# A change to a kernel

A Trainium2 kernel in raw Bass. Each change is traced through the code before it is run; then its result is given, and at the end why.

## The inputs

From the reference program:

~~~python
D_MODEL = 1024
BATCH = 1
SEQ = 256
DEPTH = 2
PLE_DIM = 256
NORM_EPS = 1e-6
MASK_VALUE = -1e30
SWA_Q_HEADS = 8
SWA_KV_HEADS = 2
SWA_HEAD_DIM = 64
SWA_WINDOW = 128
ROT_DIM = SWA_HEAD_DIM // 4
ROPE_THETA = 500000.0
GLA_HEADS = 4
GLA_DK = 64
GLA_DV = 128
GLA_GATE_RANK = 16
GLA_GATE_NORM = 16.0
GLA_CHUNK = 64
GDN_HEADS = 4
GDN_DK = 128
GDN_DV = 128
GDN_CONV = 4
GDN_CHUNK = 64
N_BRANCH = 3
N_GROUPS = 4
EXPERTS_PER_GROUP = 8
N_EXPERTS = N_GROUPS * EXPERTS_PER_GROUP
EXPERT_FF = 512
TOP_K = 2
MOE_BLOCK = 128
SWA_Q = SWA_Q_HEADS * SWA_HEAD_DIM
SWA_KV = SWA_KV_HEADS * SWA_HEAD_DIM
GLA_K = GLA_HEADS * GLA_DK
GLA_V = GLA_HEADS * GLA_DV
GDN_K = GDN_HEADS * GDN_DK
GDN_V = GDN_HEADS * GDN_DV
GDN_QKV = 2 * GDN_K + GDN_V
IN_SPLITS = (SWA_Q, SWA_KV, SWA_KV,
             GLA_K, GLA_K, GLA_V, GLA_GATE_RANK, GLA_V,
             GDN_QKV, GDN_HEADS, GDN_HEADS, GDN_V,
             N_BRANCH * D_MODEL)
IN_DIM = sum(IN_SPLITS)
~~~

The reference program's inputs, by name, type and shape:

~~~text
x: float32 [1, 256, 1024]
p: float32 [2, 1, 256, 256]
positions: int32 [1, 256]
attn_norm: float32 [2, 1024]
w_in: float32 [2, 1024, 7448]
q_norm: float32 [2, 64]
k_norm: float32 [2, 64]
sinks: float32 [2, 8]
gla_wa2: float32 [2, 16, 256]
gla_ba: float32 [2, 256]
gla_norm: float32 [2, 128]
gdn_conv: float32 [2, 4, 1536]
gdn_a_log: float32 [2, 4]
gdn_dt_bias: float32 [2, 4]
gdn_norm: float32 [2, 128]
w_br_a: float32 [2, 512, 1024]
w_br_b: float32 [2, 512, 1024]
w_br_c: float32 [2, 512, 1024]
w_o: float32 [2, 1024, 1024]
ffn_norm: float32 [2, 1024]
w_coarse: float32 [2, 1024, 4]
b_coarse: float32 [2, 4]
w_fine: float32 [2, 1024, 32]
b_fine: float32 [2, 32]
w_gate_e: float32 [2, 32, 1024, 512]
w_up_e: float32 [2, 32, 1024, 512]
w_down_e: float32 [2, 32, 512, 1024]
ple_norm: float32 [2, 1024]
w_ple_gate: float32 [2, 1024, 1024]
w_ple: float32 [2, 256, 1024]
~~~

## The kernel

This version passes the check below. Parts that the changes do not touch are left out, as marked.

~~~python
from contextlib import ExitStack
import numpy as np
import concourse.bass as bass
from concourse import mybir
F32 = mybir.dt.float32
I32 = mybir.dt.int32
ALU = mybir.AluOpType
ACT = mybir.ActivationFunctionType
AX = mybir.AxisListType
P = 128
D = 1024
SEQ = 256
T = SEQ // P
KT = D // P
EPS = 1e-6
# ... lines 16 to 18 left out
ROT = HD_A // 4
HALF = ROT // 2
H = 4
DK_B = 64
CHUNK = 64
RANK = 16
E = 32
GROUPS = 4
PER_GROUP = E // GROUPS
FF = 512
FT = FF // P
CAP = 32
TILES = P // CAP
FIRST_PASS = E // TILES
OVERFLOW = 16
UNITS = E + OVERFLOW
CHUNKS = 12
PIECE = 2048
CHUNK_N = TILES * PIECE
RING = 4
RING_LAST = (3, 0, 1)
FIRST_PAIRS = FIRST_PASS // 2
# ... lines 41 to 46 stand in the diff
    ("w_in", C_CQKV, 512), ("w_in", C_CQKV + 512, 512), ("w_in", C_CQKV + 1024, 512),
    ("w_in", C_BETA, 520), ("w_in", C_BV + 256, 272), ("w_in", C_BR, 512),
    ("w_in", C_AK, 512), ("w_in", C_BK, 512), ("w_in", C_AQ, 512),
    ("w_in", C_GATE + 2048, 512), ("w_br_c", 0, 1024), ("w_in", C_GATE + 2560, 512),
    ("w_in", C_GATE + 1024, 512), ("w_br_b", 0, 1024), ("w_in", C_GATE + 1536, 512),
    ("w_in", C_GATE, 512), ("w_br_a", 0, 1024), ("w_in", C_GATE + 512, 512),
    ("w_o", 0, 512), ("w_o", 512, 512), ("w_router", 0, 36),
]
(J_CQ, J_CK, J_CV, J_CG, J_BVT, J_BR, J_AKV, J_BK, J_AQ, J_GC0, J_WC, J_GC1, J_GB0, J_WB, J_GB1,
 J_GA0, J_WA, J_GA1, J_WO0, J_WO1, J_ROUTER) = range(21)
NS = len(STATIC)
_s = np.arange(P)[:, None]
_c = np.arange(P)[None, :]
_same = _s // CHUNK == _c // CHUNK
BASE = 8
LEVELS = (8, 16, 32)
FIRST_TABLES = ("ident", "eps", "eps4", "one")
EXPERT_TABLES = ("ones", "before", "place", "iota32", "desc32", "desc4")
def _tables():
    t = {}
    t["ident"] = _s == _c
    t["causal"] = (_s <= _c) & _same
# ... lines 69 to 87 left out
    t["eps"] = np.full((P, 1), EPS)
    t["eps4"] = np.full((P, 1), 4 * EPS)
    t["one"] = np.ones((P, 1))
    at, off, parts = {}, 0, []
    for name, a in sorted(t.items(), key=lambda item: (item[0] not in FIRST_TABLES, item[0] not in EXPERT_TABLES)):
        at[name] = (off, a.shape[1])
# ... lines 94 to 107 left out
COLS = {"attn_norm": KT, "ffn_norm": KT, "ple_norm": KT, "conv": 48}
# ... lines 109 to 115 left out
        self.sem, self.per = sem, per
    def at(self, layer, k):
        return layer * self.per + k
# ... lines 119 to 121 left out
def _build(nc, a, ctx):
    L_N = a["x_layers"]
    def sb(name, shape, dt=F32):
        return ctx.enter_context(nc.sbuf_tensor(name, shape, dt))
    def signal(name, per=1):
        return Signal(ctx.enter_context(nc.semaphore(name)), per)
    ring = sb("ring", [P, 3, SLOT])
    tab = sb("tab", [P, max(TABLES.shape[1], KEPT_N + T * D)])
# ... lines 130 to 134 left out
    x = sb("x", [P, T, D])
    h = sb("h", [P, T, D])
    hT = sb("hT", [P, KT, SEQ])
# ... lines 138 to 141 left out
    ps = ctx.enter_context(nc.psum_tensor("ps", [P, 8, 512], F32))
# ... lines 143 to 169 left out
    causal, after = table("causal"), table("after")
# ... lines 171 to 215 left out
    mergedT = bt.rearrange("p t n -> p (t n)").rearrange("p (k n) -> p k n", k=KT)
# ... lines 217 to 226 left out
        flat, at = (work, i * CHUNK_N) if i < 3 else (ring_flat, 0)
        return [flat[:, at + j * PIECE:at + (j + 1) * PIECE] for j in range(TILES)]
    def whole_pieces(i):
        flat, at = (work, i * CHUNK_N) if i < 3 else (ring_flat, 0)
# ... lines 231 to 235 left out
    w_pg = work[:, 2 * CHUNK_N:3 * CHUNK_N].rearrange("p (k n) -> p k n", k=KT)
    w_ple = ring_flat[:, 2 * SLOT + KT * 36:2 * SLOT + KT * 36 + 2 * D].rearrange("p (k n) -> p k n", k=2)
    units_at = ring_flat[:, 2 * SLOT + KT * 36:2 * SLOT + KT * 36 + 4 * OVERFLOW * E]
    M = Arena(work[:, 3 * CHUNK_N:])
    sel = M.take(T, TILES, CAP)
    selw = M.take(T, TILES, CAP)
    xgT = M.take(KT, P)
# ... lines 243 to 245 left out
    selwT = M.take(SEQ)
# ... lines 247 to 250 left out
    Q = Arena(ring_flat[:, 2 * SLOT + KT * 36 + 2 * D:])
# ... lines 252 to 272 left out
    ye, yg = units_at[:, 0:D], units_at[:, D:2 * D]
# ... lines 274 to 276 left out
        if j == 0:
            return hT_flat[:, b * 512:(b + 1) * 512]
        if j == 1:
            return early_places[1 + b // 2][:, b % 2 * 512:(b % 2 + 1) * 512]
        return weight_block(i, j, b)
    pinT = sb("pinT", [P, 2, SEQ])
    pw = tab[:, KEPT_N:KEPT_N + T * D].rearrange("p (t n) -> p t n", t=T)
    gtmp = sig_act.rearrange("p (t n) -> p t n", t=T)
    tbl = sb("tbl", [1, L_N * 64], I32)
    base_f = sb("base_f", [P, 1])
    so = [0]
    def sm(*dims):
        n = int(np.prod(dims))
        v = small[:, so[0]:so[0] + n]
        so[0] += n
        assert so[0] <= 512
        if len(dims) == 2:
            return v.rearrange("p (a b) -> p a b", a=dims[0])
        if len(dims) == 3:
            return v.rearrange("p (a b c) -> p a b c", a=dims[0], b=dims[1])
        return v
    warm = sm(2)
# ... lines 299 to 304 stand in the diff
    gabs = sm(T, H)
    nea = sm(H)
    expG = sm(T, 4, H)
    negG = sm(T, H)
    betaG = sm(T, H)
    ssq = sm(T, 8)
    decB = sm(2, T, 2)
    ssa = sm(T, 10)
    mx = sm(T, HEADS_A)
    den = sm(T, HEADS_A)
    esink = sm(T, HEADS_A)
    ra = [sm(T, 10, HALF) for _ in range(1)][0]
    inv_freq = sb("inv_freq", [P, HALF])
    rope_flat = rope_rows[:, 0:ROPE_N]
    so2 = rope_flat.rearrange("p (a r) -> p a r", a=3).rearrange("p a (t r) -> p a t r", t=T).rearrange(
        "p a t (h n) -> p a t h n", n=HALF)
    sso = sm(2, T, H)
    rmso = sm(2, T, H)
    gmx = sm(T)
    top8 = sm(T, 8)
    two_at = sm(T, 2)
    top8_at = sb("top8_at", [P, T, 8], mybir.dt.uint32)
    gsum = sm(T)
    e2 = sm(T)
    w1 = sm(T)
    w2 = sm(T)
    pk = sm(T)
    s_tab0 = signal("first_tables_loaded")
    s_tab = signal("expert_tables_loaded")
    s_att = signal("attention_tables_loaded")
    s_wple = signal("ple_weight_loaded")
    s_x0 = signal("x_loaded")
    s_posi = signal("positions_loaded")
    s_par = signal("params_loaded", 7)
    s_par_used = signal("params_used")
    s_pin = signal("ple_input_loaded")
    s_slot = [signal(f"slot{i}_loaded") for i in range(3)]
    s_ex = [signal(f"expert_class{i}_loaded", 3) for i in range(RING)]
    s_ex0 = signal("early_half_loaded")
    s_ex5 = signal("down_half_ahead_loaded")
    s_ex11 = signal("last_quarter_loaded")
    s_pgw = [signal(f"ple_gate_half{i}_loaded") for i in range(2)]
    s_static_used = signal("static_chunk_used", NS)
    s_trig = signal("trig_args_ready")
# ... lines 349 to 355 stand in the diff
    s_conv_y = signal("conv_out_ready", 3)
    s_conv_e = signal("conv_exp_ready", 3)
    s_conv_s = signal("conv_silu_ready", 3)
    s_ct_p = signal("conv_transposed", 3)
    s_ct = signal("ct_ready", 3)
    s_pj_dve = signal("output_gate_taken", 2)
    s_pj_act = signal("projection_taken", 4)
    s_gexp = signal("gate_tanh_ready", 2)
    s_nsq = signal("head_squares_ready")
    s_nr = signal("head_norms_ready")
    s_small_p = signal("small_column_parts", 2)
    s_small = signal("beta_parts_taken")
    s_beta_p = signal("beta_summed")
    s_beta_e = signal("beta_exp_ready", 3)
    s_g = signal("g_ready", 4)
    s_G_p = signal("G_summed")
    s_G = signal("G_exps_ready", 2)
    s_Gr_p = signal("G_rows_ready", T)
    s_dm = signal("decay_args_ready", T)
    s_dec = signal("decay_ready", T)
    s_kqn = signal("k_q_normed")
# ... lines 377 to 433 left out
    s_x = signal("x_updated", 3 * T)
# ... lines 435 to 437 left out
    s_pos_p = signal("positions_summed")
    s_tbl = signal("rounds_planned")
    s_units = signal("overflow_units_planned")
    s_init = signal("first_scatter_zeroed")
    s_sums0 = signal("moe_sums_zeroed")
    s_sel0 = signal("first_selection_ready")
    s_ga0 = signal("first_gathered")
    s_sel = signal("selection_ready")
    s_selw = signal("weighted_selection_ready")
    s_ga = signal("gathered")
    s_xg = signal("gathered_taken")
    s_ex_used = signal("expert_chunk_used", CHUNKS)
    s_sig = signal("silu_tanh_ready")
    s_act = signal("act_ready")
    s_swT_p = signal("weighted_selection_transposed")
    s_swT = signal("weighted_selection_taken")
    s_hg_p = signal("act_transposed")
    s_hg = signal("act_taken")
    s_ye = signal("expert_out_taken")
    s_scat = signal("scattered")
    s_part = signal("moe_sums_but_last", T)
# ... lines 459 to 466 stand in the diff
    s_pw_p = signal("ple_products", 4)
    s_pw = signal("ple_products_taken", 4)
    s_pg_p = signal("ple_gate_products", 4)
    s_pg_e = signal("ple_gate_tanhs", 4)
    s_pg = signal("ple_added", 4)
    s_out = signal("out_stored")
    BEFORE, PAIRS_AT, LAST, NEXT_TO_LAST = UNITS, UNITS + 1, UNITS + 2, UNITS + 3
    def plan(eng, L, at, lo, hi):
        return eng.value_load(tbl[0:1, bass.ds(L * 64 + at, 1)], min_val=lo, max_val=hi)
    block = ctx.enter_context(nc.Block())
    def slot_view(j):
        name, c0, n = STATIC[j]
        kt = {"w_br_a": 4, "w_br_b": 4, "w_br_c": 4}.get(name, KT)
        return ring[:, j % 3, 0:kt * n].rearrange("p (k n) -> p k n", k=kt)
    def chunk_used(L, j):
        return L * NS + j + 1
    def slot_loaded(L, j):
        return 16 * (L * len(range(j % 3, NS, 3)) + j // 3 + 1)
    @block.sync
    def _(sp):
        sp.dma_start(posi[:, :], a["positions"].rearrange("(t p) -> p t", p=P),
# ... lines 488 to 490 left out
        w_gate = a["w_gate_e"].rearrange("l e (p k) n -> (l e) p (k n)", k=KT)
        w_up = a["w_up_e"].rearrange("l e (p k) n -> (l e) p (k n)", k=KT)
# ... lines 493 to 495 left out
        for L in range(L_N):
# ... lines 497 to 506 left out
            def load_static(j):
                name, c0, n = STATIC[j]
                kt = slot_view(j).shape[1]
                src = one(a[name], L)[:, :, c0:c0 + n]
# ... lines 511 to 519 left out
            for j in range(NS):
                if L and j == J_CV:
                    load_params()
                    sp.wait_ge(s_pg_p.sem, s_pg_p.at(L - 1, 4))
# ... lines 524 to 527 left out
            def chunk_rows(n, expert, c0, c1):
                matrix = (w_gate, w_up, w_down)[n % 6 // 2]
                c = n % 2 * PIECE
                return one(matrix, expert)[:, :, c + c0:c + c1].rearrange("l p n -> (l p) n")
# ... lines 532 to 553 left out
            for place, (j, c0, c1) in zip(early_places, early_from):
                sp.dma_start(place, chunk_rows(1, first[0][j], c0, c1)).then_inc(s_ex0.sem, 16)
# ... lines 556 to 583 left out
            for n in range(6, CHUNKS - 1):
                sp.wait_ge(s_ex_used.sem, CHUNKS * last + (n - 2))
                load_expert_chunk(n, experts, slot=RING_LAST[n % 3])
                if n == 6:
                    for i in range(2):
                        sp.dma_start(w_pg[:, 4 * i:4 * i + 4, :],
                                     one(a["w_ple_gate"], L).rearrange("l (p k) n -> (l p) k n", k=KT)
# ... lines 591 to 593 left out
            for k, sem in enumerate((s_ex[(CHUNKS - 1) % RING], s_ex11)):
                for j in range(TILES):
                    sp.dma_start(pieces[j][:, k * D:(k + 1) * D],
                                 chunk_rows(CHUNKS - 1, experts[j], k * D, (k + 1) * D)).then_inc(sem.sem, 16)
        for t in range(T):
            sp.wait_ge(s_pg.sem, 4 * L_N + 3 + t)
# ... lines 600 to 602 left out
    def _(pool):
# ... lines 604 to 606 left out
        for L in range(L_N):
            pool.wait_ge(s_pg.sem, s_pg.at(L, 4))
            pool.dma_start(tab[:, KEPT_N:TABLES.shape[1]], a["tables"][:, KEPT_N:]).then_inc(s_att.sem, 16)
            pool.wait_ge(s_att.sem, 16 * (L + 1))
            for l, b in enumerate(LEVELS):
# ... lines 612 to 622 left out
            pool.memset(selwT, 0.0).then_inc(s_init.sem, 1)
    @block.tensor
    def _(pe):
        mm = nc.tensor.matmul
        tr = nc.tensor.transpose
        pe.sem_inc(s_swT_p.sem, 1)
        pe.sem_inc(s_ga.sem, 1)
        pe.wait_ge(s_tab0.sem, 16)
        for L in range(L_N):
            def h_block(t, k):
                return h[:, t, k * P:(k + 1) * P]
            def x_block(t, k):
                return x[:, t, k:D:KT]
            def transpose_tile(n, block, t):
                for q in range(2):
                    for k in range(4):
                        last = tr(ps[:, 4 + 2 * t + q, k * P:(k + 1) * P], block(t, 4 * q + k), ident)
                    last.then_inc(s_hTp.sem, 1)
            def token_major(j, t, bank, c0, n, at=0, halfway=lambda: None):
                w = slot_view(j)
                for k in range(w.shape[1]):
                    if 2 * k == w.shape[1]:
                        halfway()
                    last = mm(ps[:, bank, at:at + n], hT[:, k, t * P:(t + 1) * P], w[:, k, c0:c0 + n],
                              start=(k == 0), stop=(k == w.shape[1] - 1))
# ... lines 648 to 655 stand in the diff
                need(J_CQ + g)
                w = slot_view(J_CQ + g)
                if g == 2:
                    pe.wait_ge(s_conv_y.sem, s_conv_y.at(L, 1))
                for m in range(4):
                    b = (0 if g % 2 == 0 else 6) + m // 2
                    for k in range(KT):
                        last = mm(ps[:, b, (m % 2) * SEQ:(m % 2 + 1) * SEQ], w[:, k, m * P:(m + 1) * P],
                                  hT[:, k, :], start=(k == 0), stop=(k == KT - 1))
                last.then_inc(s_static_used.sem, 1)
            def conv_transposes(g):
                pe.wait_ge(s_conv_s.sem, s_conv_s.at(L, g + 1))
                if g:
                    pe.wait_ge(s_ct.sem, s_ct.at(L, g))
                for t in range(T):
                    for m in range(4):
                        last = tr(ps[:, 2 + t, m * P:(m + 1) * P], conv_y[:, m, t * P:(t + 1) * P], ident)
                last.then_inc(s_ct_p.sem, 1)
            channel_group(0)
            channel_group(1)
            conv_transposes(0)
# ... lines 677 to 680 left out
            def small_columns(j, bank, c0):
                w = slot_view(j)
                for k in range(2):
                    for q in range(4):
                        last = mm(ps[32 * q:32 * (q + 1), bank, 0:SEQ], w[:, 2 * q + k, c0:c0 + 32],
# ... lines 686 to 713 left out
            for t in range(T):
                for i, m in enumerate((causal, after, table("chunk0"), table("chunk1"))):
# ... lines 716 to 724 left out
            def c_transposes(i, src, b, ready):
                ready()
# ... lines 727 to 827 left out
            def scan(n, meanwhile=lambda: None):
# ... lines 829 to 836 left out
                if n:
                    for hh in range(H):
                        mm(ps[r:r + CHUNK, 2 + t, hh * P:(hh + 1) * P], qdT_c[:, hh, t * P + r:t * P + r + CHUNK],
                           Sc[:, hh, :], start=(hh == 0), stop=(hh == H - 1), skip_group_check=True)
# ... lines 841 to 847 left out
                if r:
                    for half in range(2):
                        o = CHUNK * half
                        for hh in range(H):
                            last = mm(ps[o:o + CHUNK, 2 + t, hh * P:(hh + 1) * P], attG[:, t, hh, o:o + CHUNK],
                                      vnew[:, t, hh * P:(hh + 1) * P],
                                      start=(t == 0 and half == 0 and hh == 0), stop=(hh == H - 1), skip_group_check=True)
# ... lines 855 to 880 left out
            for i, src in enumerate((qe, ke)):
# ... lines 882 to 901 left out
            for t in range(T):
                pe.wait_ge(s_ab.sem, s_ab.at(L, 2))
                for half in range(2):
# ... lines 905 to 908 left out
                    for hh in range(H):
                        last = mm(out[:, hh * P:(hh + 1) * P], attB[:, t, hh, r:r + CHUNK],
                                  bt[:, t, 512 + hh * P:512 + (hh + 1) * P], start=(hh == 0), stop=(n == 0),
                                  skip_group_check=True)
                    if n:
                        for g in range(2):
                            last = mm(out[:, g * 256:(g + 1) * 256], qeT[:, g, t * P + r:t * P + r + CHUNK],
                                      Sb[:, n - 1, g, :], start=False, stop=(g == 1), skip_group_check=True)
# ... lines 917 to 923 left out
            def gate_product(j, i, between={}):
                w = slot_view(j)
                for b in range(2):
                    c0 = (2 * i + b) * P
                    for k in range(KT):
                        if (b, k) in between:
                            between[b, k]()
                        last = mm(ps[:, i, b * SEQ:(b + 1) * SEQ], w[:, k, c0:c0 + P], hT[:, k, :],
                                  start=(k == 0), stop=(k == KT - 1))
# ... lines 933 to 941 left out
            def branch_product(i, half, jg):
                w = slot_view(jg + 1)
                for b in range(2):
                    c0 = (4 * half + 2 * i + b) * P
                    for k in range(4):
                        last = mm(ps[:, 2 + i, b * SEQ:(b + 1) * SEQ], w[:, k, c0:c0 + P], yT[:, k, :],
# ... lines 948 to 1015 left out
            def wo_product(t, f, bank, ks):
                w = slot_view(J_WO0 + f)
                for k in ks:
                    last = mm(ps[:, bank, :], mergedT[:, k, t * P:(t + 1) * P], w[:, k, :],
                              start=(k == 0), stop=(k == KT - 1))
                return last
            for ready, ks in ((10, range(4)), (11, range(4, 6)), (12, range(6, KT))):
                pe.wait_ge(s_mg.sem, s_mg.at(L, ready))
                for f in range(2):
                    last = wo_product(0, f, 4 + f, ks)
                    if ready == 12:
                        last.then_inc(s_wo.sem, 1)
            wo_product(1, 0, 1, range(KT)).then_inc(s_static_used.sem, 1)
# ... lines 1029 to 1033 left out
            pe.wait_ge(s_x.sem, s_x.at(L, 1))
            transpose_tile(1, x_block, 0)
            wo_product(1, 1, 3, range(KT)).then_inc(s_static_used.sem, 1)
            def ple_product(i, bank):
                t, f = divmod(i, 2)
                for k in range(2):
                    last = mm(ps[:, bank, :], pinT[:, k, t * P:(t + 1) * P], w_ple[:, k, f * 512:(f + 1) * 512],
# ... lines 1041 to 1045 left out
            pe.wait_ge(s_x.sem, s_x.at(L, 2))
# ... lines 1047 to 1061 left out
            def gather():
                for k in range(KT):
# ... lines 1064 to 1067 left out
            def scatter_tile(t):
                for f in range(2):
                    last = mm(ps[:, 2 * t + f, :], selwT[:, t * P:(t + 1) * P], ye[:, f * 512:(f + 1) * 512],
                              start=False, stop=False, skip_group_check=True)
# ... lines 1072 to 1074 left out
            def in_chunk(n, slot=None, block=weight_block):
                half, bank = n % 2, 6 + n % 6 // 2
                for k in range(4):
                    for j in range(TILES):
                        last = mm(ps[CAP * j:CAP * (j + 1), bank, :], xgT[:, 4 * half + k, CAP * j:CAP * (j + 1)],
# ... lines 1080 to 1106 left out
            def whole_in(pp, n):
                chunk_loaded(pp, n)
                chunk_loaded(pp, n + 1)
                for k in range(KT):
                    for j in range(TILES):
                        last = mm(ps[CAP * j:CAP * (j + 1), 6 + n % 6 // 2, :], xgT[:, k, CAP * j:CAP * (j + 1)],
                                  whole_block(n % RING, j, k), start=(k == 0), stop=(k == KT - 1))
# ... lines 1114 to 1178 left out
            def turn_partial(t):
                pe.wait_ge(s_x.sem, s_x.at(L, T + t + 1))
# ... lines 1181 to 1186 left out
            def gate_partial(t, f, half):
# ... lines 1188 to 1190 left out
                for k in range(4 * half, 4 * half + 4):
                    mm(ps[:, 2 * t + f, :], hT[:, k, t * P:(t + 1) * P], w_pg[:, k, f * 512:(f + 1) * 512],
                       start=(k == 0), stop=False, skip_group_check=True)
# ... lines 1194 to 1206 left out
            last_round_chunk(8)
            gate_of(1, 0)
            last_round_chunk(9)
            gate_of(1, 1)
            turned_act(gg, 1)
            last_round_chunk(10)
            n, slot = 11, RING_LAST[11 % 3]
            chunk_loaded(pp, n)
            for f in range(2):
                down_block(n, slot, 0, f)
            pe.wait_ge(s_ex11.sem, 64 * (L + 1))
            down_block(n, slot, 1, 0).then_inc(s_dn0.sem, 1)
            down_block(n, slot, 1, 1).then_inc(s_ex_used.sem, 1)
            pe.sem_inc(s_ga.sem, 1)
            pe.wait_ge(s_ye.sem, gg + 3)
            for q in range(2):
                for k in range(4):
                    last = tr(ps[:, 6 + q, k * P:(k + 1) * P], ye[:, 4 * q + k:D:KT], ident)
                last.then_inc(s_yeT_p.sem, 1)
            def scatter_last(t):
                for f in range(2):
# ... lines 1228 to 1245 stand in the diff
            pe.wait_ge(s_x.sem, s_x.at(L, 2 * T + 1))
# ... lines 1247 to 1253 stand in the diff
            return nc.scalar.activation(*args, **kw)
        eps, one = table("eps"), table("one")
        def table_of(function):
            fn(warm[:, 0:1], one, function)
        act.wait_ge(s_trig.sem, 1)
        fn(cossin[:, :, :, :], cossin[:, :, :, :], ACT.Sin).then_inc(s_trigd.sem, 1)
        act.sem_inc(s_swT.sem, 1)
        act.sem_inc(s_hg.sem, 1)
        act.sem_inc(s_ye.sem, 1)
        act.wait_ge(s_tab0.sem, 16)
        act.wait_ge(s_x0.sem, 16)
        for L in range(L_N):
            def rms_of_x(n, tiles=range(T)):
                for t in tiles:
                    if n == 1 and t == 1:
                        act.wait_ge(s_pl_p.sem, L + 1)
                        fn(pinT.rearrange("p k n -> p (k n)"), ps[:, 0, :], ACT.Copy).then_inc(s_pl.sem, 1)
                    if n == 0:
# ... lines 1272 to 1277 stand in the diff
                        fn(rms[:, t:t + 1], ss[:, t:t + 1], ACT.Sqrt, scale=1.0 / D, bias=eps).then_inc(s_ss.sem, 1)
                    else:
                        fn(rms[:, t:t + 1], ss[:, t:t + 1], ACT.Sqrt, scale=4.0 / D, bias=table("eps4")
# ... lines 1281 to 1286 stand in the diff
            for g in range(3):
                act.wait_ge(s_conv_y.sem, s_conv_y.at(L, g + 1))
                fn(conv_e, conv_y, ACT.Tanh, scale=0.5).then_inc(s_conv_e.sem, 1)
                if g == 2:
                    act.wait_ge(s_small_p.sem, s_small_p.at(L, 1))
                    fn(beta_parts, ps[:, 6, 0:SEQ], ACT.Copy).then_inc(s_small.sem, 1)
                    act.wait_ge(s_static_used.sem, chunk_used(L, J_CG))
                    fn(cg, ps[:, 4:6, :], ACT.Tanh, scale=0.5).then_inc(s_gexp.sem, 1)
                act.wait_ge(s_ct_p.sem, s_ct_p.at(L, g + 1))
                fn(ct[:, :, g * 512:(g + 1) * 512], ps[:, 2:4, :], ACT.Copy, scale=0.5
                   ).then_inc(s_ct.sem, 1)
            act.wait_ge(s_static_used.sem, chunk_used(L, J_BVT))
            fn(lr_parts[:, :], ps[:, 7, 0:SEQ], ACT.Copy)
            fn(bt[:, :, 768:1024], ps[:, 0:2, 0:256], ACT.Copy).then_inc(s_pj_act.sem, 1)
            act.wait_ge(s_beta_p.sem, L + 1)
            fn(ba.rearrange("p t n -> p (t n)"), ps[:, 6, SEQ:SEQ + 16], ACT.Copy).then_inc(s_beta_e.sem, 1)
            act.drain()
            fn(beta, ba[:, :, 0:4], ACT.Tanh, scale=0.5).then_inc(s_beta_e.sem, 1)
            act.wait_ge(s_g.sem, s_g.at(L, 1))
            fn(gabs, gabs, ACT.Exp, scale=-1.0)
            act.drain()
            fn(gabs, gabs, ACT.Ln, bias=one).then_inc(s_beta_e.sem, 1)
            act.wait_ge(s_nsq.sem, L + 1)
            fn(ssq, ssq, ACT.Sqrt, bias=eps).then_inc(s_nr.sem, 1)
            act.wait_ge(s_G_p.sem, L + 1)
            fn(expG.rearrange("p t a h -> p (t a h)"), ps[:, 6, 64:96], ACT.Exp).then_inc(s_G.sem, 1)
            fn(negG, ps[:, 6, 64:96].rearrange("p (t a) -> p t a", t=T)[:, :, 0:4], ACT.Copy, scale=-1.0
               ).then_inc(s_G.sem, 1)
            act.wait_ge(s_static_used.sem, chunk_used(L, J_BR))
            fn(br, ps[:, 4:6, :], ACT.Tanh, scale=0.5).then_inc(s_gexp.sem, 1)
            def take_c(i, dst, b):
                act.wait_ge(s_trc_p.sem, s_trc_p.at(L, i + 1))
                for t in range(T):
                    last = fn(dst[:, :, t * P:(t + 1) * P], ps[:, b + t, :].rearrange("p (h n) -> p h n", h=H),
                              ACT.Copy)
# ... lines 1322 to 1325 left out
            for t in range(T):
                act.wait_ge(s_dm.sem, s_dm.at(L, t + 1))
                for hh in range(H):
                    last = fn(decT[:, t, hh, :], decT[:, t, hh, :], ACT.Exp, bias=negG[:, t, hh:hh + 1])
# ... lines 1330 to 1332 left out
            fn(aq[:, :, 512:768], ps[:, 0:2, 0:256], ACT.Copy)
            fn(bt[:, :, 0:256], ps[:, 0:2, 256:512], ACT.Copy).then_inc(s_pj_act.sem, 1)
            take_c(3, qdT_c, 6)
            act.wait_ge(s_static_used.sem, chunk_used(L, J_BK))
            fn(bt[:, :, 256:768], ps[:, 0:2, :], ACT.Copy).then_inc(s_pj_act.sem, 1)
            for l in range(len(LEVELS)):
                for t in range(T):
# ... lines 1340 to 1342 left out
                    fn(Pm[:, t], ps[:, 2 + t, :].rearrange("p (h n) -> p h n", h=H), ACT.Copy).then_inc(s_P.sem, 1)
                if l == 0:
                    act.wait_ge(s_static_used.sem, chunk_used(L, J_AQ))
                    fn(aq[:, :, 0:512], ps[:, 0:2, :], ACT.Copy).then_inc(s_pj_act.sem, 1)
            act.wait_ge(s_z.sem, s_z.at(L, 2))
            fn(zab, zab, ACT.Exp, scale=-1.0)
            act.drain()
            fn(zab, zab, ACT.Ln, bias=one).then_inc(s_la.sem, 1)
            for t in range(T):
                act.wait_ge(s_wu_p.sem, s_wu_p.at(L, t + 1))
                act.wait_ge(s_trc.sem, s_trc.at(L, 4))
                fn(wT[:, :, t * P:(t + 1) * P], ps[:, 2 + t, :].rearrange("p (h n) -> p h n", h=H), ACT.Copy)
                if t == 0:
                    act.wait_ge(s_vn.sem, s_vn.at(L, 1))
                fn(u[:, t, :], ps[:, 4 + t, :], ACT.Copy).then_inc(s_wu.sem, 1)
            act.wait_ge(s_b_p.sem, L + 1)
            fn(eb.rearrange("p t n -> p (t n)"), ps[:, 0, :], ACT.Exp)
            fn(enb.rearrange("p t n -> p (t n)"), ps[:, 0, :], ACT.Exp, scale=-1.0)
# ... lines 1361 to 1363 left out
            fn(qeT.rearrange("p g n -> p (g n)"), ps[:, 4, :], ACT.Copy)
            fn(keT.rearrange("p g n -> p (g n)"), ps[:, 5, :], ACT.Copy).then_inc(s_trb.sem, 1)
            def take_yT(n):
                act.wait_ge(s_yT_p.sem, s_yT_p.at(L, n + 1))
                for t in range(T):
                    last = fn(yT[:, :, t * P:(t + 1) * P], ps[:, 6 + t, :].rearrange("p (k n) -> p k n", k=4), ACT.Copy)
                last.then_inc(s_yT.sem, 1)
            def o_norm(n):
                for t in range(T):
                    act.wait_ge(s_oc.sem, s_oc.at(L, 2 * n + t + 1))
                    for hh in range(H):
                        fn(sq_of[n][:, t, hh * P:(hh + 1) * P], ps[:, 2 + 2 * n + t, hh * P:(hh + 1) * P], ACT.Square,
                           accum_out=sso[:, n, t, hh:hh + 1])
                act.drain()
                fn(rmso[:, n], sso[:, n], ACT.Sqrt, scale=4.0 / P, bias=table("eps4")).then_inc(s_onr.sem, 1)
            table_of(ACT.Sqrt)
# ... lines 1380 to 1383 left out
            fn(ssa, ssa, ACT.Sqrt, scale=1.0 / HD_A, bias=eps).then_inc(s_ar.sem, 1)
            def gate(i):
# ... lines 1386 to 1391 left out
                fn(tmpA[:, i % 2, :], ps[:, i % 2, :], ACT.Tanh, scale=0.5).then_inc(s_gt_e.sem, 1)
# ... lines 1393 to 1396 left out
            for t in range(T):
                fn(qT_a[:, :, t * P:(t + 1) * P], ps[:, 4 + t, :].rearrange("p (g n) -> p g n", g=4), ACT.Copy)
            fn(kTa, ps[:, 6, 0:256], ACT.Copy)
            fn(kTb, ps[:, 6, 256:512], ACT.Copy).then_inc(s_tra.sem, 1)
# ... lines 1401 to 1408 left out
            for i in range(6):
                act.wait_ge(s_pt_p.sem, s_pt_p.at(L, i + 1))
                fn(pT[:, 4 * i:4 * i + 4, :], ps[:, 4 + i % 4, :].rearrange("p (k n) -> p k n", k=4), ACT.Copy
# ... lines 1412 to 1415 left out
            table_of(ACT.Sqrt)
            rms_of_x(1)
            def take_ple(i, bank):
                t, f = divmod(i, 2)
                act.wait_ge(s_pw_p.sem, s_pw_p.at(L, i + 1))
                fn(pw[:, t, f * 512:(f + 1) * 512], ps[:, bank, :], ACT.Copy).then_inc(s_pw.sem, 1)
# ... lines 1422 to 1430 left out
            act.wait_ge(s_x.sem, s_x.at(L, 2))
            act.wait_ge(s_init.sem, L + 1)
            for t in range(T):
                last = fn(ps[:, 2 * t:2 * t + 2, :].rearrange("p a (b n) -> p (a b) n", n=SEQ),
                          selwT.unsqueeze(1).broadcast_to([P, 4, SEQ]), ACT.Copy)
# ... lines 1436 to 1441 left out
            last_pair = plan(act, L, LAST, FIRST_PAIRS - 1, 4096)
            def round_front(pp, gg, r, scattered):
                act.wait_ge(s_ex_used.sem, CHUNKS * pp + (6 * r + 2))
                fn(sig, ps[:, 6, :], ACT.Tanh, scale=0.5).then_inc(s_sig.sem, 1)
                scattered()
                act.wait_ge(s_swT_p.sem, gg + (r + 2))
                fn(selwT, ps[:, 6, 0:256], ACT.Copy).then_inc(s_swT.sem, 1)
                act.wait_ge(s_hg_p.sem, gg + (r + 1))
                fn(hgT.rearrange("p k n -> p (k n)"), ps[:, 7, :], ACT.Copy).then_inc(s_hg.sem, 1)
            def expert_round(pp, gg, r):
                round_front(pp, gg, r, lambda: act.wait_ge(s_scat.sem, gg + (r + 1 - L)))
                act.wait_ge(s_ex_used.sem, CHUNKS * pp + (6 * r + 6))
                fn(ye.rearrange("p (f n) -> p f n", f=2), ps[:, 4:6, :], ACT.Copy).then_inc(s_ye.sem, 1)
            with act.Fori(0, n_pairs - 1) as g:
                pp = base + g
                for r in range(2):
                    expert_round(pp, 2 * pp, r)
            pp, gg = last_pair, 2 * last_pair
            expert_round(pp, gg, 0)
            round_front(pp, gg, 1, lambda: act.wait_ge(s_part.sem, s_part.at(L, T)))
            act.wait_ge(s_dn0.sem, L + 1)
# ... lines 1463 to 1471 stand in the diff
            rms_of_x(2, [1])
            table_of(ACT.Tanh)
            act.wait_ge(s_rs.sem, L + 1)
# ... lines 1475 to 1481 stand in the diff
                fn(gtmp[:, i % 2, :], ps[:, 2 * t + f, :], ACT.Tanh, scale=rstd[:, t:t + 1]).then_inc(s_pg_e.sem, 1)
    @block.vector
    def _(dve):
        v = nc.vector
        tt, ts, stt = v.tensor_tensor, v.tensor_scalar, v.scalar_tensor_tensor
        def over(ap, shape):
            return ap.broadcast_to(shape)
        dve.sem_inc(s_par_used.sem, 1)
        for _i in range(4):
            dve.sem_inc(s_pg.sem, 1)
        for n in range(HALF):
            v.memset(inv_freq[:, n:n + 1], float(INV_FREQ[n]))
        dve.wait_ge(s_posi.sem, 16)
        trig = rope_flat
        n_trig = 2 * T * HALF
        posf, kf2, ang2 = trig[:, 0:T], trig[:, 16:16 + n_trig], trig[:, 64:64 + n_trig]
        kf = kf2.rearrange("p (w t n) -> p w t n", w=2, t=T)
        ang = ang2.rearrange("p (w t n) -> p w t n", w=2, t=T)
        v.tensor_copy(posf, posi[:, :])
        dve.drain()
        for w in range(2):
# ... lines 1503 to 1505 left out
        for w in range(2):
            ts(kf[:, w], ang[:, w], float(1 / (2 * np.pi)), 0.25 if w == 0 else 0.0, ALU.mult, ALU.add)
        dve.drain()
        magic = float(1.5 * 2 ** 23)
        ts(kf, kf, magic, None, ALU.add)
        dve.drain()
        ts(kf, kf, magic, None, ALU.subtract)
        dve.drain()
        c1 = 6.28125
        c2 = float(np.float32(np.round((2 * np.pi - c1) * 2 ** 20) / 2 ** 20))
        c3 = float(2 * np.pi - c1 - c2)
        for c in (c1, c2, c3):
            stt(out=ang2, in0=kf2, scalar=-c, in1=ang2, op0=ALU.mult, op1=ALU.add)
            dve.drain()
        ts(ang[:, 0], ang[:, 0], float(np.pi / 2), None, ALU.add)
        dve.drain()
        ts(cossin[:, :, :, :], ang, 3.1415925, -3.1415925, ALU.min, ALU.max).then_inc(s_trig.sem, 1)
        v.memset(base_f[:, :], 0.0)
        dve.wait_ge(s_x0.sem, 16)
        dve.wait_ge(s_trigd.sem, 1)
        dve.wait_ge(s_tab0.sem, 16)
        for L in range(L_N):
            def reciprocal_rms(n):
                dve.wait_ge(s_ss.sem, s_ss.at(L, n * T + T))
                return v.reciprocal(rstd, rms)
            def normed(n, t):
                dve.wait_ge(s_ss.sem, s_ss.at(L, n * T + t + 1))
                v.reciprocal(rstd[:, t:t + 1], rms[:, t:t + 1])
                dve.drain()
                return ts(h[:, t, :].rearrange("p (k d) -> p k d", k=KT), x[:, t, :].rearrange("p (d k) -> p k d", k=KT),
                          rstd[:, t:t + 1], None, ALU.mult)
            def take_hT(n, gain, t):
                for q in (2 * t, 2 * t + 1):
                    half = q % 2
                    bank = 4 + (half if n == 2 else q)
                    dve.wait_ge(s_hTp.sem, s_hTp.at(L, 4 * n + q + 1))
                    tt(hT[:, 4 * half:4 * half + 4, t * P:(t + 1) * P],
                       ps[:, bank, :].rearrange("p (k n) -> p k n", k=4),
                       over(col(gain)[:, 4 * half:4 * half + 4].unsqueeze(2), [P, 4, P]), ALU.mult
# ... lines 1545 to 1552 stand in the diff
            taps = col("conv").rearrange("p (m j) -> p m j", j=4)
            def conv(g):
                b = 0 if g % 2 == 0 else 6
                dve.wait_ge(s_static_used.sem, chunk_used(L, J_CQ + g))
                if g:
                    dve.wait_ge(s_ct_p.sem, s_ct_p.at(L, g))
                src = ps[:, b:b + 2, :].rearrange("p a (m n) -> p (a m) n", m=2)
                for d in range(4):
                    for m in range(4):
                        w = taps[:, 4 * g + m, 3 - d:4 - d]
                        if d == 0:
                            last = ts(conv_y[:, m, :], src[:, m, :], w, None, ALU.mult)
                        else:
                            last = stt(out=conv_y[:, m, d:], in0=src[:, m, 0:SEQ - d], scalar=w,
                                       in1=conv_y[:, m, d:], op0=ALU.mult, op1=ALU.add)
                    if d < 3:
                        dve.drain()
                last.then_inc(s_conv_y.sem, 1)
                dve.wait_ge(s_conv_e.sem, s_conv_e.at(L, g + 1))
                twice_gated(conv_y, conv_e, conv_y).then_inc(s_conv_s.sem, 1)
            conv(0)
            conv(1)
# ... lines 1575 to 1579 left out
            ts(beta, beta, 1.0, 0.5, ALU.add, ALU.mult)
# ... lines 1581 to 1601 left out
            v.reciprocal(ssq, ssq)
            dve.drain()
            ts(ssq[:, :, 0:4], ssq[:, :, 0:4], float(128 ** -0.5), None, ALU.mult)
            dve.drain()
            qc, kc, vc = ct[:, :, 0:512], ct[:, :, 512:1024], ct[:, :, 1024:1536]
            def by_head(out, in0, scale, **kw):
                return tt(heads(out), heads(in0), over(scale.unsqueeze(3), [P, T, H, P]), ALU.mult)
# ... lines 1609 to 1649 left out
            def heads_of(bank):
                return ps[:, bank, :].rearrange("p (h n) -> p h n", h=H)
# ... lines 1652 to 1727 left out
            ts(la, la, 1.0 / 16.0, None, ALU.mult).then_inc(s_lar.sem, 1)
# ... lines 1729 to 1746 left out
            def head_norm(n, bank, gate, gain):
# ... lines 1748 to 1750 left out
                v.reciprocal(rmso[:, n], rmso[:, n])
                dve.drain()
                by_head(y, ps[:, bank:bank + 2, :], rmso[:, n])
# ... lines 1754 to 1774 left out
            v.reciprocal(ssa, ssa)
# ... lines 1776 to 1804 left out
            for odd, b in enumerate((6, 4)):
# ... lines 1806 to 1827 left out
            v.reciprocal(den, den)
# ... lines 1829 to 1840 left out
            for t in range(T):
# ... lines 1842 to 1848 left out
                last.then_inc(s_x.sem, 1)
                take_hT(1, "ffn_norm", t)
                normed(1, t)
            dve.wait_ge(s_static_used.sem, chunk_used(L, J_ROUTER))
            for t in range(T):
                stt(out=lg[:, t, :], in0=ps[:, 4 + t, 0:36], scalar=rstd[:, t:t + 1], in1=row("b_router"),
# ... lines 1855 to 1909 left out
            ts(pair_at, iota[:, 0:2], 8.0, over_total[:, 0:1], ALU.mult, ALU.is_lt)
# ... lines 1911 to 1913 left out
            ts(row_f[:, PAIRS_AT:PAIRS_AT + 1], over_pairs, float(FIRST_PAIRS), None, ALU.add)
# ... lines 1915 to 1919 left out
            ts(base_f[:, :], row_f[:, LAST:LAST + 1], 1.0, None, ALU.add)
            dve.drain().then_inc(s_tbl.sem, 1)
            def take_gathered():
                for half in range(2):
                    last = tt(xgT[:, 4 * half:4 * half + 4, :], ps[:, 4 + half, :].rearrange("p (k n) -> p k n", k=4),
# ... lines 1925 to 1954 left out
            ts(unit_off, unit_off, 1.0, float(CAP), ALU.add, ALU.mult)
# ... lines 1956 to 1966 left out
            ts(w1, e2, 1.0, None, ALU.add)
# ... lines 1968 to 1970 left out
            v.reciprocal(w1, w1)
# ... lines 1972 to 2016 left out
            for t in range(T):
                dve.wait_ge(s_part.sem, s_part.at(L, t + 1))
                tt(x[:, t, :].rearrange("p (f n) -> p f n", f=2), x[:, t, :].rearrange("p (f n) -> p f n", f=2),
                   ps[:, 2 * t:2 * t + 2, :], ALU.add).then_inc(s_x.sem, 1)
            for t in range(T):
                take_hT(2, "ple_norm", t)
            activate(pp, gg, 1)
            dve.sem_inc(s_sel.sem, 1)
            dve.sem_inc(s_xg.sem, 1)
            for q in range(2):
                dve.wait_ge(s_yeT_p.sem, s_yeT_p.at(L, q + 1))
                tt(xgT[:, 4 * q:4 * q + 4, :], ps[:, 6 + q, :].rearrange("p (k n) -> p k n", k=4),
                   over(col("ple_norm")[:, 4 * q:4 * q + 4].unsqueeze(2), [P, 4, P]), ALU.mult).then_inc(s_yeT.sem, 1)
            dve.drain().then_inc(s_par_used.sem, 1)
            for t in range(T):
                dve.wait_ge(s_acc.sem, s_acc.at(L, t + 1))
                tt(x[:, t, :].rearrange("p (f n) -> p f n", f=2), x[:, t, :].rearrange("p (f n) -> p f n", f=2),
                   ps[:, 4:6, :], ALU.add).then_inc(s_x.sem, 1)
            reciprocal_rms(2).then_inc(s_rs.sem, 1)
            dve.drain()
            for i in range(4):
                f, t = divmod(i, 2)
                e = gtmp[:, i % 2, :]
                dve.wait_ge(s_pg_e.sem, s_pg_e.at(L, i + 1))
                twice_gated(e, e, pw[:, t, f * 512:(f + 1) * 512])
# ... lines 2042 to 2047 stand in the diff
    i = {k: np.asarray(v) for k, v in inputs.items()}
    L = i["w_in"].shape[0]
    def by_feature(g):
        return g.reshape(L, P, -1)
    conv = i["gdn_conv"].transpose(0, 2, 1).reshape(L, 12, P, 4).transpose(0, 2, 1, 3).reshape(L, P, 48)
    arrays = {
        "x": i["x"].reshape(SEQ, D),
        "p": i["p"].reshape(L, SEQ, PLE),
        "positions": i["positions"].reshape(SEQ),
        "tables": TABLES,
        "cols": np.concatenate([by_feature(i["attn_norm"]), by_feature(i["ffn_norm"]), by_feature(i["ple_norm"]),
                                conv], -1),
        "rows": np.concatenate([np.tile(i["q_norm"], (1, HEADS_A)), np.tile(i["k_norm"], (1, KV_A)), i["gla_norm"],
                                i["gdn_norm"], i["sinks"], i["gdn_dt_bias"], i["gdn_a_log"], i["b_coarse"],
                                i["b_fine"]], -1),
        "wa2": np.concatenate([i["gla_wa2"], i["gla_ba"][:, None, :]], 1),
        "w_router": np.concatenate([i["w_coarse"], i["w_fine"]], -1),
    }
    for name in ("w_in", "w_br_a", "w_br_b", "w_br_c", "w_o", "w_gate_e", "w_up_e", "w_down_e", "w_ple_gate",
                 "w_ple"):
        arrays[name] = i[name]
# ... lines 2069 to 2075 left out
    a["out"] = nc.dram_tensor("out_x", (SEQ, D), F32, kind="ExternalOutput").ap()
# ... lines 2077 to 2079 left out
~~~

## The check

Each version is built for the chip and then run in the instruction-level simulator with its race detector on. The run must end, and the outputs must be finite and agree with the reference within bounds. A version can fail by a data race, a semaphore race, a deadlock, NaN or inf, wrong values, a read of memory that it has not written, or a refusal by the build. The simulator fills memory that was never written with NaN and refuses most reads of bytes that still belong to an earlier tile. The race detector takes semaphore waits and drains, with what follows from them, as order. Queue order serves between TensorE's matmuls and transposes, except in the row-tile case below; on another engine it does not order a compute instruction's write after an earlier compute instruction's read, whatever the distance. It also counts as data races, when nothing orders them, two engines on one PSUM bank and 32-partition quadrant, reads included; two matmuls from different row tiles of one tiling mode into one bank and quadrant; and two Pool instructions in which different Q7 cores both read or both write the same 16 partitions, the cores being counted from each operand's start partition. A wait on an engine's compute instruction covers its earlier compute instructions. Most reads of SBUF or PSUM bytes last written under another tensor's name are refused, padding included.

## Change 1, to the kernel above

~~~diff
--- before.py
+++ after.py
@@ -41,6 +41,7 @@
 PAIRS_LIMIT = FIRST_PAIRS + OVERFLOW // (2 * TILES)
 PLE = 256
 SLOT = 8 * 520
+GATE_PARTS = ((0, 0, 512, 6), (1, 0, 256, 7), (1, 256, 512, 4))
 C_AQ, C_AK, C_BQ, C_BK, C_BV, C_LR, C_BR = 0, 512, 768, 1024, 1280, 1792, 1808
 C_CQKV, C_BETA, C_CG, C_GATE = 2320, 3856, 3864, 4376
 STATIC = [
@@ -299,6 +300,8 @@
     ss = sm(T)
     rms = sm(T)
     rstd = sm(T)
+    half_ss = sm(T)
+    half_bias = sm(T)
     ba = sm(T, 8)
     beta = sm(T, H)
     gdec = sm(T, H)
@@ -349,7 +352,7 @@
     s_trigd = signal("trig_done")
     s_zero = signal("zeros_ready")
     s_ss = signal("rms_ready", 3 * T)
-    s_h = signal("h_normed")
+    s_h = signal("first_tile_h_normed")
     s_rs = signal("ple_rstd_ready")
     s_hTp = signal("h_transposed", 3 * 4)
     s_hT = signal("hT_ready", 3 * 4)
@@ -459,8 +462,12 @@
     s_dn0 = signal("last_down_first_half")
     s_yeT_p = signal("last_out_transposed", 2)
     s_yeT = signal("last_out_transposed_taken", 2)
-    s_yg_p = signal("last_out_gated", 2)
-    s_yg = signal("last_out_gated_taken", 2)
+    s_yg_p = signal("last_out_gated", 3)
+    s_yg = signal("last_out_gated_taken", 3)
+    s_ssq = signal("half_squares_ready")
+    s_ssb = signal("half_squares_scaled")
+    s_rs1 = signal("second_tile_rstd_ready")
+    s_h1 = signal("second_tile_h_normed")
     s_acc = signal("moe_done", T)
     s_pl_p = signal("ple_transposed")
     s_pl = signal("ple_taken")
@@ -648,8 +655,8 @@
                 return last
             def need(j):
                 pe.wait_ge(s_slot[j % 3].sem, slot_loaded(L, j))
-            for t in range(T):
-                pe.wait_ge(s_h.sem, L * T + t + 1)
+            for t, ready in enumerate((s_h, s_h1)):
+                pe.wait_ge(ready.sem, L + 1)
                 transpose_tile(0, h_block, t)
             pe.wait_ge(s_hT.sem, s_hT.at(L, 4))
             def channel_group(g):
@@ -1228,18 +1235,24 @@
                     last = mm(ps[:, 4 + f, :], selwT[:, t * P:(t + 1) * P], ye[:, f * 512:(f + 1) * 512],
                               start=True, stop=True)
                 last.then_inc(s_acc.sem, 1)
-            def gate_last(f):
+            def gate_last(i):
+                f, c0, c1, bank = GATE_PARTS[i]
+                if i == 2:
+                    pe.wait_ge(s_x.sem, s_x.at(L, 2 * T + 2))
                 for k in range(KT):
-                    if f == 0 and k % 4 == 0:
+                    if i == 0 and k % 4 == 0:
                         pe.wait_ge(s_yeT.sem, s_yeT.at(L, k // 4 + 1))
-                    last = mm(ps[:, 6 + f, :], xgT[:, k, :], w_pg[:, k, f * 512:(f + 1) * 512],
+                    last = mm(ps[:, bank, c0:c1], xgT[:, k, :], w_pg[:, k, f * 512 + c0:f * 512 + c1],
                               start=(k == 0), stop=(k == KT - 1))
                 last.then_inc(s_yg_p.sem, 1)
-            def scatter_gate(f):
-                pe.wait_ge(s_yg.sem, s_yg.at(L, f + 1))
+            def scatter_gate(i):
+                f, c0, c1, bank = GATE_PARTS[i]
+                pe.wait_ge(s_yg.sem, s_yg.at(L, i + 1))
                 for t in range(T):
-                    mm(ps[:, 2 * t + f, :], selwT[:, t * P:(t + 1) * P], yg[:, f * 512:(f + 1) * 512],
-                       start=False, stop=True, skip_group_check=True).then_inc(s_pg_p.sem, 1)
+                    last = mm(ps[:, 2 * t + f, c0:c1], selwT[:, t * P:(t + 1) * P], yg[:, f * 512 + c0:f * 512 + c1],
+                              start=False, stop=True, skip_group_check=True)
+                    if c1 == 512:
+                        last.then_inc(s_pg_p.sem, 1)
             pe.wait_ge(s_swT.sem, gg + 3)
             scatter_last(0)
             gate_last(0)
@@ -1247,7 +1260,9 @@
             scatter_last(1)
             scatter_gate(0)
             gate_last(1)
+            gate_last(2)
             scatter_gate(1)
+            scatter_gate(2)
     @block.scalar
     def _(act):
         def fn(*args, **kw):
@@ -1272,6 +1287,13 @@
                         act.wait_ge(s_pg.sem, 4 * L + 3 + t)
                     else:
                         act.wait_ge(s_x.sem, s_x.at(L, 2 * (n - 1) * T + t + 1))
+                    if n == 0 and L:
+                        act.wait_ge(s_ssb.sem, L)
+                        fn(h[:, t, 512:D], x[:, t, 512:D], ACT.Square, accum_out=ss[:, t:t + 1])
+                        act.drain()
+                        fn(rms[:, t:t + 1], ss[:, t:t + 1], ACT.Sqrt, scale=1.0 / D, bias=half_bias[:, t:t + 1]
+                           ).then_inc(s_ss.sem, 1)
+                        continue
                     fn(h[:, t, :], x[:, t, :], ACT.Square, accum_out=ss[:, t:t + 1])
                     act.drain()
                     if n < 2:
@@ -1281,6 +1303,9 @@
                            ).then_inc(s_ss.sem, 1)
             table_of(ACT.Sqrt)
             rms_of_x(0)
+            act.wait_ge(s_rs1.sem, L + 1)
+            fn(h[:, 1, :].rearrange("p (k d) -> p k d", k=KT), x[:, 1, :].rearrange("p (d k) -> p k d", k=KT), ACT.Copy,
+               scale=rstd[:, 1:2]).then_inc(s_h1.sem, 1)
             table_of(ACT.Tanh)
             act.wait_ge(s_par.sem, 112 * (L + 1))
             fn(nea, row("a_log"), ACT.Exp)
@@ -1463,9 +1488,10 @@
             fn(ye[:, 0:512], ps[:, 4, :], ACT.Copy)
             act.wait_ge(s_ex_used.sem, CHUNKS * pp + CHUNKS)
             fn(ye[:, 512:D], ps[:, 5, :], ACT.Copy).then_inc(s_ye.sem, 1)
-            def take_gate(f):
-                act.wait_ge(s_yg_p.sem, s_yg_p.at(L, f + 1))
-                fn(yg[:, f * 512:(f + 1) * 512], ps[:, 6 + f, :], ACT.Copy).then_inc(s_yg.sem, 1)
+            def take_gate(i):
+                f, c0, c1, bank = GATE_PARTS[i]
+                act.wait_ge(s_yg_p.sem, s_yg_p.at(L, i + 1))
+                fn(yg[:, f * 512 + c0:f * 512 + c1], ps[:, bank, c0:c1], ACT.Copy).then_inc(s_yg.sem, 1)
             table_of(ACT.Sqrt)
             rms_of_x(2, [0])
             take_gate(0)
@@ -1475,7 +1501,13 @@
             for i in range(4):
                 f, t = divmod(i, 2)
                 if i == 2:
+                    if L + 1 < L_N:
+                        for tile in range(T):
+                            act.wait_ge(s_pg.sem, s_pg.at(L, 5 + tile))
+                            last = fn(h[:, tile, 0:512], x[:, tile, 0:512], ACT.Square, accum_out=half_ss[:, tile:tile + 1])
+                        last.then_inc(s_ssq.sem, 1)
                     take_gate(1)
+                    take_gate(2)
                 if i >= 2:
                     act.wait_ge(s_pg.sem, s_pg.at(L, i + 3))
                 act.wait_ge(s_pg_p.sem, s_pg_p.at(L, i + 1))
@@ -1545,8 +1577,9 @@
                        ).then_inc(s_hT.sem, 1)
             def twice_gated(out, half_tanh, gated):
                 return stt(out=out, in0=half_tanh, scalar=1.0, in1=gated, op0=ALU.add, op1=ALU.mult)
-            for t in range(T):
-                normed(0, t).then_inc(s_h.sem, 1)
+            normed(0, 0).then_inc(s_h.sem, 1)
+            dve.wait_ge(s_ss.sem, s_ss.at(L, 2))
+            v.reciprocal(rstd[:, 1:2], rms[:, 1:2]).then_inc(s_rs1.sem, 1)
             dve.wait_ge(s_par.sem, 112 * (L + 1))
             for t in range(T):
                 take_hT(0, "attn_norm", t)
@@ -2042,6 +2075,9 @@
                 dve.drain()
                 xs = x[:, t, f * 512:(f + 1) * 512]
                 stt(out=xs, in0=e, scalar=0.5, in1=xs, op0=ALU.mult, op1=ALU.add).then_inc(s_pg.sem, 1)
+                if i == 1 and L + 1 < L_N:
+                    dve.wait_ge(s_ssq.sem, L + 1)
+                    ts(half_bias, half_ss, 1.0 / D, EPS, ALU.mult, ALU.add).then_inc(s_ssb.sem, 1)
 def kernel(**inputs):
     import concourse.bacc as bacc
     from concourse.bass_utils import run_bass_kernel_spmd
~~~

### Trace

1. The diff, hunk by hunk.
- `GATE_PARTS` gives (f, c0, c1, bank): (0,0,512,6), (1,0,256,7), (1,256,512,4).
- `half_ss` and `half_bias` are added, two columns of `small` each.
- `s_h` is renamed. `s_yg_p` and `s_yg` go to 3 per layer. `s_ssq`, `s_ssb`, `s_rs1` and `s_h1` are new.
- PE waits `s_h` for tile 0 and `s_h1` for tile 1, both at L+1.
- `gate_last` and `scatter_gate` run over three parts, in banks 6, 7 and 4.
- ACT's `rms_of_x(0)` squares only columns 512:1024 when L > 0, with bias `half_bias`.
- ACT writes `h[:, 1, :]` by a scaled Copy.
- ACT's `take_gate` has three parts, and ACT squares columns 0:512 before `take_gate(1)`.
- DVE normalises tile 0 only, gives the reciprocal for tile 1, and computes `half_bias` after i == 1.

2. Space. With HALF = 8, T = 2, H = 4 and 8 heads, `warm` through `rstd` is 8 columns and the new pair makes 12. `ba`, `beta`, `gdec`, `gabs` and `nea` reach 56; `expG`, `negG` and `betaG` 104; `ssq` and `decB` 128; `ssa` 148; `mx`, `den` and `esink` 196; `ra` 356; `sso` and `rmso` 388; `gmx`, `top8` and `two_at` 410; the five last pairs 420. `assert so[0] <= 512` holds. Four more semaphores is small growth against the 256 on the core, of which some are reserved.

3. First half of the sum of squares: is x final when it is read? DVE's i = 0 is (f0, t0) and i = 1 is (f0, t1). `s_pg` starts at 4, so they raise it to 4L+5 and 4L+6. ACT waits `s_pg.at(L, 5 + tile)`, which is 4L+5 and 4L+6, before reading `x[:, tile, 0:512]`. DVE's i = 2 and i = 3 write columns 512:1024 only. The read is ordered and sees final values.

4. Does scratch `h[:, tile, 0:512]` collide? `rms_of_x(2, ...)` wrote all of `h[:, t, :]` earlier on ACT, with `act.drain()` after each Square. The new Squares come later. The next writers are DVE's `normed(0, 0)`, behind `s_ss`, and ACT's new Copy into tile 1, behind further drains. No write overlaps an undrained one.

5. `half_ss` to `half_bias`. At L = 0 of 2, ACT raises `s_ssq` to 1 on its second Square, which covers the first. DVE waits `s_ssq >= 1`, computes half_ss/1024 + 1e-6, and raises `s_ssb` to 1. At L = 1 ACT waits `s_ssb >= 1`, squares columns 512:1024 into `ss`, drains, and takes sqrt(ss/1024 + half_bias). That equals sqrt(full/1024 + eps). L = 0 keeps the whole-row branch through the `L` test. Both guards say `L + 1 < L_N`, so at the last layer there is neither increment nor wait. For more layers the rewrite of `half_ss` sits behind `s_ssb`, and that of `half_bias` behind the `s_ss` chain.

6. Is the second half of x complete when squared? `act.wait_ge(s_pg.sem, 4 * L + 3 + t)` at L = 1 waits for 7 and 8. DVE's i = 2 (f1, t0) and i = 3 (f1, t1) of layer 0 give exactly 7 and 8. The old `ss` and `rms` readers are behind ACT's earlier wait on `s_rs`, since DVE's `reciprocal_rms(2)` waited for the Sqrts. That closes it.

7. Who normalises tile 1? DVE waits `s_ss.at(L, 2)`, writes `rstd[:, 1:2]` and raises `s_rs1` to L+1. ACT waits for that value and copies x times rstd in the (k d) order that `normed` uses, then raises `s_h1`. At L = 0 the full-width Square had written `h[:, 1, :]`, but it was drained. An earlier reader of `rstd[:, 1:2]` is the previous layer's i = 3 tanh, for which DVE waited by `s_pg_e`. The next rewrite is in `normed(1, 1)`, behind `s_hTp`, which PE raises only after `s_h1`. The drain inside the removed `normed(0, 1)` guarded its own reciprocal; ACT now gets that value through the semaphore.

8. Semaphore counts at PE. `s_h` rises once per layer, by tile 0's normalisation, and `s_h1` once; PE asks L+1 of each. Tile 0's transposes fill banks 4 and 5, tile 1's 6 and 7, as `take_hT(0, ...)` reads them. Uses of `s_h` in left-out lines cannot be judged.

9. Does bank 4 conflict in part 2? Its last earlier user is DVE's x update for t = 1, reading `ps[:, 4:6, :]`. That raises `s_x` to `at(L, 6)`, since six increments belong to a layer. `gate_last(2)` waits `s_x.at(L, 2 * T + 2)`, also 6. The Trainium skill's PSUM page makes any two engines in one bank and quadrant a collision, and this wait separates them. ACT's earlier read of bank 4 into `ye` is behind `s_ye`. The next layer's transposes into bank 4 follow `scatter_gate(2)`, which waited for `s_yg` at 3, hence after ACT's read.

10. Bank 7 in part 1: DVE's read for `xgT` is behind `s_yeT.at(L, 2)`, waited in `gate_last(0)`. ACT reads bank 7 while PE works in bank 4, and bank 4 while PE may scatter into banks 1 and 3. All are distinct banks.

11. Values of the parts. Part 1 makes `yg` columns 512:768, part 2 makes 768:1024; `w_pg` is sliced alike. The scatters add into `ps[:, 2t+1, 0:256]` and `[256:512]`. The skill's PSUM page says a start clears its own bank's bits only; `start=True` in bank 4 or 7 leaves banks 0 to 3 alone, whose full-width `gate_partial` groups set the bits. Two starts never share an open bank.

12. `s_pg_p`: part 0 has c1 = 512 and gives two increments, part 1 none, part 2 two, so four in all. ACT's i = 2 waits for 3: the t = 0 scatter of part 2, issued after both of part 1. The t = 1 scatter still running writes bank 3 while ACT reads bank 1. SP's wait on `at(L-1, 4)` still fits.

13. Could the new waits form a cycle? ACT's `s_pg` waits need DVE's i = 0 and 1, which need ACT's tanhs already issued and `scatter_gate(0)`, issued before `gate_last(1)`. PE's `s_x` at 6 needs only `scatter_last(1)` before it. DVE's `s_ssq` wait needs only those `s_pg` values. At a layer's start ACT's `s_rs1` wait precedes its `s_par` wait, and DVE's reciprocal likewise precedes its own. Every chain runs forward.

14. Operands: ACT's Copy takes a `[P,1]` scale and the Sqrt a `[P,1]` bias, both in SBUF, which ScalarE allows; DVE's `ts` reads and writes SBUF. `ACT.Square` between tanhs needs its table only.

15. Weighing. No fault was found. The riskiest new access is `gate_last(2)` writing bank 4, closed by `pe.wait_ge(s_x.sem, s_x.at(L, 2 * T + 2))`. Next is the split sum of squares, closed by the `s_pg` and `s_ssb` waits. What remains is an unseen use of `s_h`. The forecast is a pass.

Verdict before the run: it passes the check (chance of passing: 90 in 100).

### Result

The version passed the check. It also gave the right result on a Trainium2 chip.

## Why change 1 passed

A near version failed with a data race:

~~~text
PsumBankConflict: PSUM bank conflict (core 0): Activation READ(ps) and the earlier PE WRITE(ps) both use PSUM bank 7, partitions 0-31, and nothing orders them: the earlier instruction is PE instruction #2046 and engine Activation is only synchronized with PE instructions through #2038.
Prior Instruction I-3600 :  PE Matmult out=[dt.float32@ps_set+3840:[[4096, 128], [1, 256]]] in=[dt.float32@work_set+24320:[[28864, 128], [1, 256]], dt.float32@work_set+25984:[[28864, 128], [1, 128]]] start_tensor_calc=False stop_tensor_calc=True tile_size=(128, 128) tile_position=(0, 0)  update:S[last_out_gated]++1
[cut]
~~~

From that version to this one:

~~~diff
--- before.py
+++ after.py
@@ -42,5 +42,5 @@
 PLE = 256
 SLOT = 8 * 520
-GATE_PARTS = ((0, 0, 512), (1, 0, 256), (1, 256, 512))
+GATE_PARTS = ((0, 0, 512, 6), (1, 0, 256, 7), (1, 256, 512, 4))
 C_AQ, C_AK, C_BQ, C_BK, C_BV, C_LR, C_BR = 0, 512, 768, 1024, 1280, 1792, 1808
 C_CQKV, C_BETA, C_CG, C_GATE = 2320, 3856, 3864, 4376
@@ -1237,13 +1237,15 @@
                 last.then_inc(s_acc.sem, 1)
             def gate_last(i):
-                f, c0, c1 = GATE_PARTS[i]
+                f, c0, c1, bank = GATE_PARTS[i]
+                if i == 2:
+                    pe.wait_ge(s_x.sem, s_x.at(L, 2 * T + 2))
                 for k in range(KT):
                     if i == 0 and k % 4 == 0:
                         pe.wait_ge(s_yeT.sem, s_yeT.at(L, k // 4 + 1))
-                    last = mm(ps[:, 6 + f, c0:c1], xgT[:, k, :], w_pg[:, k, f * 512 + c0:f * 512 + c1],
+                    last = mm(ps[:, bank, c0:c1], xgT[:, k, :], w_pg[:, k, f * 512 + c0:f * 512 + c1],
                               start=(k == 0), stop=(k == KT - 1))
                 last.then_inc(s_yg_p.sem, 1)
             def scatter_gate(i):
-                f, c0, c1 = GATE_PARTS[i]
+                f, c0, c1, bank = GATE_PARTS[i]
                 pe.wait_ge(s_yg.sem, s_yg.at(L, i + 1))
                 for t in range(T):
@@ -1488,7 +1490,7 @@
             fn(ye[:, 512:D], ps[:, 5, :], ACT.Copy).then_inc(s_ye.sem, 1)
             def take_gate(i):
-                f, c0, c1 = GATE_PARTS[i]
+                f, c0, c1, bank = GATE_PARTS[i]
                 act.wait_ge(s_yg_p.sem, s_yg_p.at(L, i + 1))
-                fn(yg[:, f * 512 + c0:f * 512 + c1], ps[:, 6 + f, c0:c1], ACT.Copy).then_inc(s_yg.sem, 1)
+                fn(yg[:, f * 512 + c0:f * 512 + c1], ps[:, bank, c0:c1], ACT.Copy).then_inc(s_yg.sem, 1)
             table_of(ACT.Sqrt)
             rms_of_x(2, [0])
~~~

The easiest place to break is the split of the f = 1 gate product into two halves that ScalarE takes separately. ACT's `take_gate(1)` starts once `s_yg_p` reaches `s_yg_p.at(L, 2)`, while PE, with no wait on that read, goes straight from `gate_last(1)` to `gate_last(2)`. The two halves must therefore stand in different banks. `GATE_PARTS` does this with `(1, 0, 256, 7), (1, 256, 512, 4)`.

In the near version both halves used `ps[:, 6 + f, c0:c1]`, which is bank 7. The message's `ps_set+3840` is 7 × 512 + 256, the second half. PE #2046 is eight matmuls after #2038, a whole `KT` loop, and it updates `last_out_gated`. So it is the last matmul of `gate_last(2)`, and the ACT read is likely `take_gate(1)`, which is covered only through #2038. Disjoint columns do not help. The rule, from the message and the skill's PSUM page, is one engine at a time per bank and 32-partition quadrant.

The new bank 4 was last read by DVE in `ps[:, 4:6, :]` for t = 1, which raises `s_x` to `at(L, 6)`. The added `pe.wait_ge(s_x.sem, s_x.at(L, 2 * T + 2))` waits for that same 6. Bank 4 without that wait is not run.

The trace in hindsight. The forecast was right. Steps 9 and 10 decided it: step 9 matched the wait value 6 to DVE's last read of bank 4, and step 10 had "ACT reads bank 7 while PE works in bank 4", the very pair that collided in the near version. Recounted and agreeing: 420 columns of `small`, four `s_pg_p` increments per layer, and 4L+5 and 4L+6 for the half squares. Step 8 left open a use of `s_h` in lines left out; the pass settles that no such use breaks the checked run.

To carry over. When one PSUM product is split into parts so that another engine can take the first early, check that the next part's matmuls go to a different bank from the one being read, and that a wait covers the last reader of the bank they move to.
